# A change to a kernel

A Trainium2 kernel in Tile for eight cores. Each change is traced through the code before it is run; then its result is given, and at the end why.

## The inputs

From the reference program:

~~~python
D_MODEL = 1024
BATCH = 1
SEQ = 256
DEPTH = 2
N_MIXERS = 2
N_SELF_HEADS = 12
N_MEM_HEADS = 4
HEAD_DIM = 64
SELF_WIDTH = N_SELF_HEADS * HEAD_DIM
MEM_WIDTH = N_MEM_HEADS * HEAD_DIM
MIX_WIDTH = SELF_WIDTH + MEM_WIDTH
N_MEM = 256
D_FF = -(-8 * D_MODEL // (3 * 256)) * 256
FOX_Q_BLOCK = 128
MOBA_BLOCK = 256
MOBA_TOPK = 3
MOBA_Q_CHUNK = 32
N_FOX_LAYERS = (DEPTH + 1) // 2
N_MOBA_LAYERS = DEPTH // 2
FOX_PROJ = 3 * SELF_WIDTH + N_SELF_HEADS + MEM_WIDTH
MOBA_PROJ = 3 * SELF_WIDTH + MEM_WIDTH
NEG = -1e30
RMS_EPS = 1e-6
kernel_name = "hybrid_fox_moba_memory_trunk"
_drawn_inputs = setup_float32
def setup_float32(seed: int = 0) -> dict:
    key = jax.random.key(0)
    ks = jax.random.split(key, 14)
    f32 = jnp.float32
    x = jax.random.normal(ks[0], (BATCH, SEQ, D_MODEL), f32)
    mem = jax.random.normal(ks[1], (BATCH, N_MEM, D_MODEL), f32)
    norm_mix = 1.0 + 0.02 * jax.random.normal(ks[2], (DEPTH, D_MODEL), f32)
    norm_mem = 1.0 + 0.02 * jax.random.normal(ks[3], (DEPTH, D_MODEL), f32)
    norm_ffn = 1.0 + 0.02 * jax.random.normal(ks[4], (DEPTH, D_MODEL), f32)
    norm_final = 1.0 + 0.02 * jax.random.normal(ks[5], (D_MODEL,), f32)
    w_in_fox = jax.random.normal(ks[6], (N_FOX_LAYERS, D_MODEL, FOX_PROJ), f32) * D_MODEL ** -0.5
    b_fgate = jax.random.uniform(ks[7], (N_FOX_LAYERS, N_SELF_HEADS), f32, 1.0, 4.0)
    w_in_moba = jax.random.normal(ks[8], (N_MOBA_LAYERS, D_MODEL, MOBA_PROJ), f32) * D_MODEL ** -0.5
    w_mem_kv = jax.random.normal(ks[9], (DEPTH, D_MODEL, 2 * MEM_WIDTH), f32) * D_MODEL ** -0.5
    w_out = jax.random.normal(ks[10], (DEPTH, MIX_WIDTH, D_MODEL), f32) * MIX_WIDTH ** -0.5
    w_gate_up = jax.random.normal(ks[11], (DEPTH, D_MODEL, 2 * D_FF), f32) * D_MODEL ** -0.5
    w_down = jax.random.normal(ks[12], (DEPTH, D_FF, D_MODEL), f32) * D_FF ** -0.5
    return {"x": x, "mem": mem, "norm_mix": norm_mix, "norm_mem": norm_mem,
            "norm_ffn": norm_ffn, "norm_final": norm_final, "w_in_fox": w_in_fox,
            "b_fgate": b_fgate, "w_in_moba": w_in_moba, "w_mem_kv": w_mem_kv,
            "w_out": w_out, "w_gate_up": w_gate_up, "w_down": w_down}
def setup_float32(seed=0):
    import zlib
    import numpy as np
    out = dict(_drawn_inputs(seed))
    spreads = {}
    factors = {'norm_mix': 3.76, 'norm_mem': 8.0, 'norm_ffn': 2.828, 'norm_final': 2.701}
    for name, (base, spread) in spreads.items():
        noise = np.random.default_rng([zlib.crc32(name.encode()), seed]).standard_normal(out[name].shape)
        drawn = base * np.exp(spread * noise) if base else spread * noise
        out[name] = __import__('jax').numpy.asarray(drawn.astype(out[name].dtype))
    for name, factor in factors.items():
        out[name] = (out[name] * factor).astype(out[name].dtype)
    return out
def setup_inputs():
    return {k: jnp.asarray(v).astype(jnp.bfloat16) for k, v in setup_float32(0).items()}
~~~

## The kernel

This version passes the check below. Parts that the changes do not touch are left out, as marked.

~~~python
import numpy as np
from contextlib import ExitStack
from concourse import mybir, bass
GROUPS = [list(range(8))]
BF = mybir.dt.bfloat16
HF = mybir.dt.float16
F32 = mybir.dt.float32
A = mybir.AluOpType
AF = mybir.ActivationFunctionType
AX = mybir.AxisListType
ET = mybir.EngineType
FF = 352
# ... lines 13 to 43 left out
        self.name, self.eng, self.dur, self.fn = name, eng, dur, fn
        self.dep_names, self.alloc, self.free, self.xfer = list(deps), len(alloc), len(free), xfer
class Planner:
    def __init__(self, banks, tune, gates):
        self.ops, self.by, self.banks, self.tune, self.gates = [], {}, banks, tune, gates
    def op(self, name, eng, dur, fn, deps=(), alloc=(), free=(), xfer=None):
# ... lines 50 to 69 left out
    def plan(self):
# ... lines 71 to 80 left out
        while live:
# ... lines 82 to 109 left out
            for _ in range(o.alloc):
                bank_t.remove(min(bank_t))
            for _ in range(o.free):
                bank_t.append(o.end + 0.1)
            live.remove(o)
            if o.eng == "SP":
                sp_seq.pop(0)
            order.append(o)
            for u in o.users:
                u.left -= 1
                u.ready = max(u.ready, o.avail if o.xfer else o.end + _lat(o.eng, u.eng))
                if not u.left:
                    live.append(u)
# ... lines 123 to 175 stand in the diff
    out = outs[0][0]
    pid = nc.sync.partition_id()
    self_core = pid < 6
    pid_a = nc.scalar.partition_id()
    mem_core = pid_a > 5
    mem_sel = (pid + 2) >> 3
    ctab = nc.inline_tensor(_core_table(), name="core_table")
# ... lines 183 to 185 left out
    with ExitStack() as st:
# ... lines 187 to 190 left out
        wpp = st.enter_context(tc.psum_pool(name="warm", bufs=1))
        def ps(name, dtype=F32):
            return pp.tile([128, 512 if dtype == F32 else 1024], dtype, name=name, tag="ps")
        def W(name, shape, dtype=BF):
            return wp.tile(shape, dtype, name=name)
        def T(name, shape, dtype=F32):
            return tp.tile(shape, dtype, name=name)
# ... lines 198 to 208 left out
        st.enter_context(tc.manual_schedule(engines={ET.PE, ET.Activation, ET.DVE, ET.Pool, ET.SP}))
        def bcast(dst, src, **kw):
            s = sems.pop(0)
            inc = cc.remote_dma_broadcast_einops(dst, src, remote_sem=s, **kw)
            cc.wait_inc(s, inc, acquire=[dst])
# ... lines 214 to 217 left out
        kv_sb = W("kv_sb", [128, 2, 1024])
        gr = W("gr", [32, 128])
        ct = W("ct", [128, 4], F32)
        bfg = W("bfg", [128, 2])
        gfin = W("gfin", [128, 128])
        xc = W("xc", [128, 2, 128])
        wf = W("wf", [128, 8, 2])
        wq = [W(f"wq{l}", [128, 8, 128]) for l in range(2)]
        wk = [W(f"wk{l}", [128, 8, 128]) for l in range(2)]
        wv = [W(f"wv{l}", [128, 8, 128]) for l in range(2)]
        wo = [W(f"wo{l}", [128, 8, 128]) for l in range(2)]
        wg = [W(f"wg{l}", [128, 8, FF]) for l in range(2)]
        wu = [W(f"wu{l}", [128, 8, FF]) for l in range(2)]
# ... lines 231 to 234 left out
        ld = nc.sync.dma_start
        def rows2(a):
            return a.rearrange("(t p) d -> p t d", p=128)
        def wsrc(a, off, n, k0=0, kn=8):
# ... lines 239 to 246 left out
        def reads(tile, inst):
            for i in first_reader[tile.name]:
                dep(inst, i, "either load")
# ... lines 250 to 259 left out
        def load_gu(l, w, off, k0, kn):
            return [ld(out=w[l][:, k0:k0 + kn, :], in_=wsrc(ins["w_gate_up"][l], pid * FF + off, FF, k0, kn))]
        def load_d(l, part):
            if part < 2:
                return [ld(out=wda[l][:, part, :], in_=ins["w_down"][l, 128 * part:128 * part + 128, :])]
            return [ld(out=wdb[l][:], in_=ins["w_down"][l, 256:352, :])]
# ... lines 266 to 268 left out
        P = Planner(7, TUNE, GATES)
        V = {}
        P0 = P.op
        def load(name, fn, dur, deps=()):
            P0(name, "SP", 0.45, fn, deps=deps, xfer=(1.0, dur, 0.9))
        def bc(name, fn, dep_, dur=0.73):
            P0(name, "POOL", 0.06, fn, deps=[dep_], xfer=(0.42, dur, 0.35))
        identb = W("identb", [128, 128])
# ... lines 277 to 282 stand in the diff
        vpad = per("vpad", [128, 2, 192])
        vmem = [ap.tile([128, 2, 192], HF, name=f"vmem{t}") for t in range(2)]
        act = per("act", [128, 384])
        warm_ps = wpp.tile([128, 512], F32, name="warm_ps")
        gT = W("gT", [128, 32], F32)
        gkv = W("gkv", [128, 8], F32)
        nl0 = ap.tile([128, 2, 2], HF, name="nl0")
        nl1 = ap.tile([128, 2], HF, name="nl1")
        def warm(n):
            for _ in range(n):
                nc.tensor.matmul(warm_ps[:], lhsT=wsrc_t[:, 0:128], rhs=wsrc_t[:], start=True, stop=True)
        nc.vector.memset(gr[:], 0.0)
        nc.vector.memset(wsrc_t[:], 0.0)
        nc.gpsimd.memset(identb[:], 0.0)
        nc.gpsimd.affine_select(out=identb[:], in_=identb[:], compare_op=A.not_equal, fill=1.0,
                                base=0, pattern=[[-1, 128]], channel_multiplier=1)
# ... lines 299 to 304 stand in the diff
        nc.gpsimd.memset(M[:], 0.0)
        nc.gpsimd.affine_select(out=M[:], in_=M[:], compare_op=A.is_ge, fill=-1e30, base=0,
                                pattern=[[-1, 256]], channel_multiplier=1)
        P0("consts", "POOL", 3.6, lambda: None)
        def zero_pads():
            for t in range(2):
                nc.gpsimd.memset(vpad[0][t][:], 0.0)
            for t in range(2):
                for l in range(2):
                    nc.gpsimd.memset(act[l][t][:, FF:], 0.0)
# ... lines 315 to 317 left out
        P0("pid", "SP", 0.0, lambda: None)
        for t in range(2):
            load(f"x{t}", lambda t=t: ld(out=x_sb[:, t, :], in_=ins["x"][0, 128 * t:128 * t + 128, :]), 0.78)
        P0("pid_load", "SP", 0.95, lambda: None)
# ... lines 322 to 326 left out
        def small():
# ... lines 328 to 341 left out
        INST = {}
        def gload(name, fn, dur):
            def go():
                for i in fn():
                    dep(i, INST[GATES[name]], "after that step's instruction")
            load(name, go, dur)
        def m_(ssq, scale, eps, name):
            V[name + "_m"] = T(name + "_m", [128, 1])
            nc.vector.tensor_scalar(V[name + "_m"][:], V[ssq][:], scale / 1024, V[eps][:] if isinstance(eps, str) else eps,
                                    op0=A.mult, op1=A.add)
        def pow_(name):
            V[name] = ap.tile([128, 1], F32, name=name)
            nc.gpsimd.tensor_tensor(V[name][:], V[name + "_m"][:], neghalf[:], op=A.pow)
        def inv_sqrt(name, ssq, scale, eps, deps):
            P0(name + "_m", "DVE", 0.1, lambda: m_(ssq, scale, eps, name), deps=deps)
            P0(name, "POOL", 0.51, lambda: pow_(name), deps=[name + "_m"])
        xT = ap.tile([128, 8, 256], HF, name="xT")
        kvT = ap.tile([128, 8, 256], HF, name="kvT")
        memT = ap.tile([128, 8, 256], HF, name="memT")
        def square(name, src, t, eng):
            junk = T("junk", [128, 1024], BF)
            V[name] = ap.tile([128, 1], F32, name=name)
            if eng == "ACT":
                i = nc.scalar.activation(junk[:], src[:, t, :], AF.Square, accum_out=V[name][:])
            else:
# ... lines 367 to 411 stand in the diff
        def fps_f():
            V["fps"] = ps("fps")
            for t in range(2):
                for k in range(8):
                    nc.tensor.matmul(V["fps"][:, 2 * t:2 * t + 2], lhsT=xT[:, k, 128 * t:128 * t + 128], rhs=wf[:, k, :],
                                     start=(k == 0), stop=(k == 7))
        P0("fps", "PE", 0.4, fps_f, deps=XG + ["wf"], alloc=[1])
        def z_f():
            V["z"] = T("z", [128, 2, 2])
            nc.vector.tensor_tensor(V["z"][:], V["fps"][:, 0:4].rearrange("p (t h) -> p t h", t=2),
                                    bfg[:].unsqueeze(1).to_broadcast([128, 2, 2]), op=A.add)
        P0("z", "DVE", 0.08, z_f, deps=["fps", "bfg"], free=[1])
        def ln_f():
            az = T("az", [128, 2, 2])
            nc.scalar.activation(az[:], V["z"][:], AF.Abs)
            e = T("e", [128, 2, 2])
            nc.scalar.activation(e[:], az[:], AF.Exp, scale=-1.0)
# ... lines 429 to 431 left out
        def nl_f():
            nl = T("nl", [128, 2, 2])
# ... lines 434 to 436 left out
        sc, sc2, epss, epss4, xs = [], [], [], [], []
# ... lines 438 to 447 left out
        def ds_f(t):
            nc.vector.tensor_scalar(ds[t][:], identh[:], V[f"s{t}"][:], None, op0=A.mult)
        def xs_f(t):
            V[f"xs{t}"] = c = ap.tile([128, 128], HF, name=f"xs{t}")
            nc.gpsimd.tensor_scalar(c[:], xc[:, t, :], V[f"s{t}"][:], None, op0=A.mult)
        for t in range(2):
            inv_sqrt(f"s{t}", f"xssq{t}", 1.0, 1.0, [f"xsq{t}"])
            P0(f"scales{t}", "POOL", 0.9, lambda t=t: scales(t), deps=[f"s{t}"])
            P0(f"ds{t}", "DVE", 0.13, lambda t=t: ds_f(t), deps=[f"s{t}"])
            P0(f"xs{t}", "POOL", 0.58, lambda t=t: xs_f(t), deps=[f"s{t}", "xc"])
        def v3(p):
            return p.rearrange("p (h d) -> p h d", h=2)
        Q = [ap.tile([128, 256], HF, name=f"Q{l}") for l in range(2)]
        K = [ap.tile([128, 256], HF, name=f"K{l}") for l in range(2)]
        kmem = ap.tile([128, 256], HF, name="kmem")
        def wide(name, w, src):
            V[name] = p = ps(name)
            for k in range(8):
# ... lines 466 to 474 stand in the diff
            for t in range(2):
                for k in range(8):
                    i = nc.tensor.matmul(p[:, 128 * t:128 * t + 128], lhsT=src[:, k, 128 * t:128 * t + 128], rhs=w[:, k, :],
# ... lines 478 to 484 stand in the diff
        P0("v0", "DVE", 0.4, v0_f, deps=["vps", "zero_pads"], free=[1])
# ... lines 486 to 492 stand in the diff
                   deps=[f"mT{t}{part}"], free=[1])
        MG = [f"mG{t}{p}" for t in range(2) for p in "ab"]
        def bias(l, t):
            S = V[f"S{l}{t}"] = [ps(f"S{t}{h}") for h in range(2)]
            for h in range(2):
                s = S[h]
                def decay(j, cols, **kw):
                    src = nl0[:, j, h:h + 1] if l == 0 else nl1[:, h:h + 1]
                    nc.tensor.matmul(s[:, cols], lhsT=src.to_broadcast([128, 128]),
                                     rhs=U[:, 0:cols.stop - cols.start], **kw)
                if t == 0:
                    nc.tensor.matmul(s[:, 0:256], lhsT=identb[:], rhs=M[:], start=True, stop=False)
                    decay(0, slice(0, 128), start=False, stop=False)
                else:
                    decay(0, slice(0, 256), start=True, stop=False)
                    decay(1, slice(128, 256), start=False, stop=False)
                    nc.tensor.matmul(s[:, 128:256], lhsT=identb[:], rhs=M[:, 0:128], start=False, stop=False)
        def scores(l, t):
            S = V[f"S{l}{t}"]
            ts = slice(128 * t, 128 * t + 128)
            for h in range(2):
                hs = slice(64 * h, 64 * h + 64)
                if l == 1 and t == 0:
                    nc.tensor.matmul(S[h][:, 128:256], lhsT=Q[l][hs, ts], rhs=kmem[hs, 128:256], start=False, stop=False)
                    nc.tensor.matmul(S[h][:, 0:128], lhsT=Q[l][hs, ts], rhs=K[l][hs, 0:128], start=False, stop=True)
                else:
# ... lines 519 to 526 stand in the diff
            def ex(h):
# ... lines 528 to 534 stand in the diff
                nc.vector.reciprocal(rc[:], V["sm" + n][:])
                V["rc" + n] = T("rcx", [128, 2, 64], HF)
                nc.vector.tensor_copy(V["rc" + n][:], rc[:].unsqueeze(2).to_broadcast([128, 2, 64]))
            def tr(h):
                V[f"pt{n}{h}"] = ps("pT", HF)
                for b in range(2):
                    nc.tensor.transpose(V[f"pt{n}{h}"][:, 128 * b:128 * b + 128], V[f"pr{n}{h}"][:, 128 * b:128 * b + 128], identh[:])
            def cp(h):
                V[f"pts{n}{h}"] = T("pts", [128, 256], HF)
                (nc.vector.tensor_copy if h == 0 else nc.scalar.copy)(V[f"pts{n}{h}"][:], V[f"pt{n}{h}"][:, 0:256])
            def rb():
                V["rb" + n] = ps("rb")
                nc.tensor.matmul(V["rb" + n][:, 0:128], lhsT=V["rc" + n][:].rearrange("p h d -> p (h d)"),
                                 rhs=ds[t][:], start=True, stop=True)
            def rbs():
                V["rbs" + n] = T("rbs", [128, 128], HF)
# ... lines 551 to 563 left out
            for h in range(2):
# ... lines 565 to 568 left out
                P0(f"pv{n}{h}", "PE", 0.14, lambda h=h: pv(h), deps=[f"cp{n}{h}"] + vdeps + ([f"pv{n}0"] if h else []),
                   alloc=[1] if h == 0 else [])
            P0("rd" + n, "DVE", 0.28, rd, deps=[f"ex{n}0", f"ex{n}1"])
            P0("rb" + n, "PE", 0.07, rb, deps=["rd" + n, f"ds{t}"], alloc=[1])
            P0("rbs" + n, "DVE", 0.2, rbs, deps=["rb" + n], free=[1])
            P0("hpay" + n, "DVE", 0.2, ev, deps=[f"pv{n}1", "rbs" + n], free=[1])
            bc("hd" + n, lambda: bcast(hd_all[l][t][:], V["hpay" + n][:], repeat="R (a k) t -> S (R a) k t", sizes=dict(k=8)), "hpay" + n)
        def ssq_share(key, src, dep_, sall, sname):
            def sq():
                V["sq" + key] = T("sq", [128, 128], BF)
                nc.scalar.activation(V["sq" + key][:], V[src][:, 0:128], AF.Square)
            def mm():
                V["sqp" + key] = ps("sqps")
                nc.tensor.matmul(V["sqp" + key][:, 0:1], lhsT=V["sq" + key][:], rhs=onesb[:], start=True, stop=True)
            def cpy():
                V["sp" + key] = T("sp", [128, 1])
                INST["sp" + key] = nc.vector.tensor_copy(V["sp" + key][:], V["sqp" + key][:, 0:1])
            P0("sq" + key, "ACT", 0.2, sq, deps=[src, dep_])
            P0("sqp" + key, "PE", 0.03, mm, deps=["sq" + key], alloc=[1])
            P0("sp" + key, "DVE", 0.07, cpy, deps=["sqp" + key], free=[1])
# ... lines 589 to 598 stand in the diff
                nc.scalar.copy(V[name + "_hi"][:], V[src][:, 0:128])
            def lo():
                V[name + "_lo"] = ap.tile([128, 128], HF, name=name + "_lo")
                nc.vector.tensor_tensor(V[name + "_lo"][:], V[src][:, 0:128], V[name + "_hi"][:], op=A.subtract)
            P0(name + "_hi", "ACT", 0.16, hi, deps=dep_)
            P0(name, "DVE", 0.2, lo, deps=[name + "_hi"], free=[1])
        def carry(p, name, **kw):
            nc.tensor.matmul(p[:, 0:128], lhsT=identh[:], rhs=V[name + "_hi"][:], start=True, stop=False)
            nc.tensor.matmul(p[:, 0:128], lhsT=identh[:], rhs=V[name + "_lo"][:], start=False, stop=False)
        def attn_out(l, t):
            n = f"{l}{t}"
            def mm():
                V["wo" + n] = p = ps("wops")
                if l == 0:
                    nc.tensor.matmul(p[:, 0:128], lhsT=V[f"xs{t}"][:], rhs=identh[:], start=True, stop=False)
                else:
                    carry(p, f"h2{t}")
                for k in range(8):
                    nc.tensor.matmul(p[:, 0:128], lhsT=wo[l][:, k, :], rhs=hd_all[l][t][:, k, :], start=False, stop=(k == 7))
# ... lines 618 to 625 stand in the diff
            ssq_total("rh" + n, "s1a" + n, s1_all[l][t], 4.0, f"epssq{t}")
        def ffn(l, t):
            n = f"{l}{t}"
            def c_f():
                V["c" + n] = T("c", [128, 1])
                nc.vector.tensor_scalar(V["c" + n][:], V["rh" + n][:], V["rh" + n][:], V[f"sdbl{t}"][:], op0=A.mult, op1=A.mult)
            def gu(nm, w, c0, c1, o):
                if o == 0:
                    V[nm + n] = ps(nm)
                for k in range(8):
                    nc.tensor.matmul(V[nm + n][:, o:o + c1 - c0], lhsT=h1_all[l][t][:, k, :], rhs=w[l][:, k, c0:c1], start=(k == 0), stop=(k == 7))
            def th(i, src, w):
                V[f"th{n}{i}"] = T(f"th{i}", [128, w])
                INST[f"th{i}{n}"] = nc.scalar.activation(V[f"th{n}{i}"][:], V[src + n][:, 0:w], AF.Tanh, scale=V["rh" + n][:])
            def sg(i, src, w):
                V[f"sg{n}{i}"] = T(f"sg{i}", [128, w])
# ... lines 642 to 650 left out
            def cp(i):
                w = (256, 128)[i]
                V[f"aT{n}{i}"] = T(f"aT{i}", [128, w], HF)
                INST[f"aT{i}{n}"] = nc.vector.tensor_copy(V[f"aT{n}{i}"][:], V[f"aTp{n}{i}"][:, 0:w])
            def down(b, js):
                if "part" + n not in V:
                    V["part" + n] = ap.tile([128, 8, 128], HF, name="part" + n)
                ws = [(wda[l][:, 0, :], 128), (wda[l][:, 1, :], 128), (wdb[l][:, :], 96)]
                if 0 in js:
                    V[f"dp{n}{b}"] = ps("dps")
                for j in js:
                    w, m = ws[j]
                    nc.tensor.matmul(V[f"dp{n}{b}"][:], lhsT=V[f"aT{n}{j // 2}"][0:m, 128 * (j % 2):128 * (j % 2) + 128],
                                     rhs=w[0:m, 512 * b:512 * b + 512], start=(j == 0), stop=(j == 2))
            def dcp(b):
                INST[f"part{n}{b}"] = (nc.scalar.copy if b == 0 else nc.vector.tensor_copy)(
# ... lines 667 to 675 stand in the diff
            P0("th1" + n, "ACT", 0.23, lambda: th(1, "gu", 96), deps=["gu" + n, "rh" + n])
            P0("sg1" + n, "DVE", 0.17, lambda: sg(1, "gu", 96), deps=["th1" + n])
            P0("ac1" + n, "DVE", 0.24, lambda: ac(1, "gu", 128, 96), deps=["sg1" + n, "c" + n, "zero_pads"], free=[1])
            P0("aTp0" + n, "PE", 0.14, lambda: tr(0), deps=["ac0" + n], alloc=[1])
            P0("aT0" + n, "DVE", 0.2, lambda: cp(0), deps=["aTp0" + n], free=[1])
# ... lines 681 to 689 stand in the diff
        def sum0(t):
            n = f"0{t}"
            def mm():
                V[f"sum{t}"] = p = ps("sps")
                carry(p, "h1" + n)
                for k in range(8):
                    nc.tensor.matmul(p[:, 0:128], lhsT=pd_all[0][t][:, k, :], rhs=identh[:], start=False, stop=(k == 7))
            def pay():
# ... lines 698 to 704 stand in the diff
            ssq_total(f"r2{t}", f"s2a{t}", s2_all[0][t], 1.0, f"epss{t}")
        def proj1(t):
            aT = h2_all[0][t]
            ts = slice(128 * t, 128 * t + 128)
            def mm(j, w):
                V[f"p1{j}{t}"] = p = ps("p1" + j)
                for k in range(8):
                    nc.tensor.matmul(p[:, 0:128], lhsT=aT[:, k, :], rhs=w[:, k, :], start=(k == 0), stop=(k == 7))
            def scale(j):
                V[f"{j}s{t}"] = T(j + "s", [128, 128], HF)
                nc.scalar.activation(V[f"{j}s{t}"][:], V[f"p1{j}{t}"][:, 0:128], AF.Copy, scale=V[f"r2{t}"][:])
            def rs():
                V[f"rs{t}"] = T("rs", [128, 1])
                nc.vector.tensor_scalar(V[f"rs{t}"][:], V[f"r2{t}"][:], ct[:, 0:1], None, op0=A.mult)
# ... lines 719 to 722 left out
                V[f"{j}T{t}"] = ps(j + "T", HF)
# ... lines 724 to 733 left out
            P0(f"K1{t}", "DVE", 0.27, lambda: nc.vector.scalar_tensor_tensor(K[1][:, ts], V[f"kT{t}"][:, 0:128], ct[:, 0:1], kmem[:, ts],
                                                                          op0=A.mult, op1=A.add), deps=[f"kT{t}", "km"], free=[1])
        def final(t):
            n = f"1{t}"
            def mm():
                V[f"y{t}"] = p = ps("yps")
                nc.tensor.matmul(p[:, 0:128], lhsT=V["h1" + n + "_hi"][:], rhs=identh[:], start=True, stop=False)
                nc.tensor.matmul(p[:, 0:128], lhsT=V["h1" + n + "_lo"][:], rhs=identh[:], start=False, stop=False)
                for k in range(8):
                    nc.tensor.matmul(p[:, 0:128], lhsT=identh[:], rhs=pd_all[1][t][:, k, :], start=False, stop=(k == 7))
            def pay():
                V[f"payf{t}"] = T("pay", [128, 128], HF)
                nc.vector.tensor_tensor(V[f"payf{t}"][:], V[f"y{t}"][:, 0:128], gfin[:], op=A.mult)
            def sq():
                junk = T("junk2", [128, 128], BF)
                V[f"spf{t}"] = T("sp", [128, 1])
                nc.scalar.activation(junk[:], V[f"y{t}"][:, 0:128], AF.Square, accum_out=V[f"spf{t}"][:])
            def out_():
# ... lines 752 to 767 stand in the diff
        gload("wo1", lambda: load_o(1), 0.77)
        gload("gfin", lambda: [ld(out=gfin[:], in_=ins["norm_final"][:].unsqueeze(0).to_broadcast([128, 128]))], 0.18)
        gload("wg1a", lambda: load_gu(1, wg, 0, 0, 4), 1.1)
        gload("wg1b", lambda: load_gu(1, wg, 0, 4, 4), 1.1)
        gload("wu1a", lambda: load_gu(1, wu, 2816, 0, 4), 1.1)
        gload("wu1b", lambda: load_gu(1, wu, 2816, 4, 4), 1.1)
        for p_, d in enumerate((0.76, 0.79, 0.6)):
            gload("wd1" + "abc"[p_], lambda p_=p_: load_d(1, p_), d)
        BD = ["nl", "M", "consts"]
        attention(0, 0, ["Q0", "K0"], BD, ["v0"])
        attention(0, 1, ["Q0", "K0"], BD, ["v0"])
        attn_out(0, 0)
# ... lines 780 to 788 stand in the diff
        P0("vm", "DVE", 0.55, vm_f, deps=["vmps", "zero_pads"], free=[1])
        sum0(0)
        sum0(1)
        proj1(0)
        attention(1, 0, ["Q10", "K10"], ["p1k0"], ["v10", "vm"])
        proj1(1)
        attention(1, 1, ["Q11", "K11", "K10"], ["p1k1"], ["v10", "v11"])
        def tanh_set():
            nc.scalar.preload_act_table_set("exp_and_others")
        P0("tanh_set", "ACT", 1.3, tanh_set, deps=["ex001", "ex011", "hpay01"])
# ... lines 799 to 801 left out
        ffn(1, 1)
        final(0)
        final(1)
        order = P.plan()
        pe = 2.6
        for o in order:
# ... lines 808 to 813 stand in the diff
~~~

## The check

Each version is built for the chip and then run in the instruction-level simulator with its race detector on. The run must end, and the outputs must be finite and agree with the reference within bounds. A version can fail by a data race, a semaphore race, a deadlock, NaN or inf, wrong values, a read of memory that it has not written, or a refusal by the build. The simulator fills memory that was never written with NaN and refuses most reads of bytes that still belong to an earlier tile. Tile gives a tile its slot at its first write; tiles of one tag take their slots in the order in which the code first writes them, while other ready work may be reordered; a deadlock over slots is found when the kernel is built. The race detector takes semaphore waits and drains, with what follows from them, as order. Queue order serves between TensorE's matmuls and transposes, except in the row-tile case below; on another engine it does not order a compute instruction's write after an earlier compute instruction's read, whatever the distance. It also counts as data races, when nothing orders them, two engines on one PSUM bank and 32-partition quadrant, reads included; two matmuls from different row tiles of one tiling mode into one bank and quadrant; and two Pool instructions in which different Q7 cores both read or both write the same 16 partitions, the cores being counted from each operand's start partition. A wait on an engine's compute instruction covers its earlier compute instructions. Most reads of SBUF or PSUM bytes last written under another tensor's name are refused, padding included.

## Change 1, to the kernel above

~~~diff
--- before.py
+++ after.py
@@ -123,53 +123,11 @@
         assert len(order) == len(self.ops), "a step never became ready"
         order.sort(key=lambda o: o.start)
         return order
-TUNE = {
-    "hpay01": 99.0, "ex010": 43.3, "spa01": 75.3, "qT1": 1.9, "bias01": 44.1, "gu11": -17.3, "dq001": 28.9,
-    "ex001": 39.5, "cp011": 25.7, "p1k1": 20.6, "sqpa11": -34.8, "hd00": 28.5, "gu01": -20.5, "gu00": 14.7,
-    "dq100": 15.7, "aT010": -7.1, "dq000": 7.8, "vm": 21.2, "xn1": -8.1, "scores10": 13.4, "dq101": 15.9, "dp110": -1.4,
-    "dp001": 23.9, "aTp001": 17.8, "sqa11": -7.5, "mx010": 21.0, "p1q0": 9.8, "wu0b": 0.9, "s1_m": -22.5, "kr0_m": 15.2,
-    "s2a0": -13.0, "ac101": 15.5, "kps": 9.0, "kG0b": -4.2, "rh00_m": 2.0, "up10": -14.1, "pd10": 6.3, "kG1b": 6.0,
-    "spb1": -3.7, "xr0": -3.3, "dp101": 4.8, "part111": 8.0, "dq010": 1.8, "wo10": -9.9, "wo01": 10.8, "y1": -4.8,
-    "tr111": 6.2, "kr1_m": -9.4, "s2a1": -2.0, "kT1": 0.6, "payf1": 24.3, "ac011": -1.2, "aTp011": 21.5, "ex101": 12.6,
-    "wu1b": -0.6, "ds0": -8.7, "scales0": 1.0, "rf0_t": 11.4, "mx000": 22.7, "pid": 8.6, "h110": 15.3, "wg0b": -11.8,
-    "pv111": 6.1, "ds1": -6.7, "rb10": 8.8, "cp010": 12.6, "nl": -0.5, "vmps": -0.2, "rf1_t": 2.4, "mx011": 24.1,
-    "xT1a": -9.4, "K10": 13.3, "gp00": 8.1, "kn1": 9.2, "bias00": -2.1, "s1a00": 1.1, "rh00_t": 9.6, "y0": 2.2,
-    "xn0": -2.7, "store0": 6.3, "sqa01": 16.9, "part011": 3.3, "h101": 21.0, "spa10": 10.1, "sqpb0": 8.1, "h20": 6.7,
-    "K0": -1.6, "xT1b": 25.2, "gfin": -13.0, "rbs11": -6.8, "r21": -14.4, "aT001": 11.0, "dp011": 9.3, "small": 7.3,
-    "r21_t": 2.0, "part001": 6.4, "s1a01": 28.1, "rd01": 1.2, "pay01": 18.0, "h101_hi": 17.3, "mT1a": -3.9, "up11": 9.8,
-    "pd11": 10.7, "ex000": 2.1, "kr1": -2.3, "xG1a": 6.6, "gu10": 5.1, "part01": 10.3, "pay00": 15.4, "ex100": 7.4,
-    "pay10": -12.7, "rf1": 5.9, "part000": 4.8, "bias11": 1.1, "kT0b": 1.7, "sqpa10": -7.9, "wg1b": 9.2, "ln": -4.9,
-    "th011": 7.2, "sg110": -2.9, "part10": -2.2, "th000": 0.3, "scores11": -1.7, "mx110": -4.7, "ex110": -13.3,
-    "c11": -13.4, "th010": 20.9, "mG0a": 2.6, "rh10_m": 12.1, "K11": -10.8, "sqpa01": 18.3, "rh01_t": 20.6, "up00": 8.0,
-    "z": -5.4, "wu1a": 0.5, "part110": 7.0, "ks1": -3.7, "rb00": 5.1, "xs0": 2.2, "mG1b": -3.0, "v0": 5.7, "rd10": 22.9,
-    "rs0": -4.6, "rd11": -14.2, "h2a0": 0.3, "r20_m": -8.3, "ks0": 2.8, "sqf0": 11.2, "mx001": 6.9, "pv001": 3.2,
-    "sg011": -9.7, "wo00": 17.7, "wq1": 1.6, "kv": -6.6, "kT1a": -4.2, "wd0b": 7.2, "rb11": -9.9, "spa11": -12.6,
-    "rh11_m": -14.1, "rs1": -0.1, "aTp110": 3.5, "h1a00": 8.9, "c00": 11.2, "ac000": 7.2, "mT0b": 10.9, "cp100": -0.3,
-    "bfg": -7.1, "xsq0": -5.5, "hpay00": 2.3, "dp000": 13.5, "part00": 6.4, "wq0": 3.1, "part100": -2.5, "pv011": 11.8,
-    "sqb1": -14.4, "v11": -4.8, "h20_hi": 6.5, "store1": 1.6, "s0_m": -12.4, "tr000": 6.4, "sqa00": 2.3, "tr110": -10.6,
-    "h1a11": -8.8, "rh11_t": -7.8, "r20_t": -0.4, "aTp010": 1.4, "hd10": 8.9, "pay20": -3.7, "kG0a": 5.9, "rh10": -0.1,
-    "tr100": 4.2, "tr101": -0.4, "c10": 7.6, "sg111": 6.4, "rb01": 11.3, "sqpa00": 13.2, "pd00": -1.6, "ex111": -12.0,
-    "wo11": -6.7, "sqa10": -3.0, "tr001": 17.1, "qs0": 0.7, "fps": 3.6, "rd00": 4.5, "sg100": 7.8, "v10": -6.6,
-    "x1": 1.3, "dp100": 4.0, "wv1": -12.6, "wd0a": -2.5, "xT0a": 2.0, "sqb0": 8.1, "p1v0": -0.8, "qT0": -0.5,
-    "rf0_m": 2.3, "tr010": 11.8, "h110_hi": -9.1, "bias10": 1.7, "h1a10": 7.6, "p1v1": -3.4, "rbs00": 2.2,
-    "aTp000": 9.8, "aT100": 12.1, "pid_load": -2.9, "hpay11": -11.8, "wd0c": 9.2, "kT0a": 9.3, "xr1_m": -2.9,
-    "gp01": 5.2, "up01": 1.1, "th001": -1.1, "dq011": 4.4, "pd01": 8.1, "fa0": 2.3, "ac010": 2.7, "gp11": 0.8,
-    "dq110": -1.3, "dq111": 6.5, "wk0": -2.8, "sqpb1": -1.3, "h21": 1.5, "r21_m": -0.7, "p1q1": 4.6, "rf1_m": -1.3,
-    "cp000": 2.5, "cp101": 0.5, "aTp101": 2.7, "rbs10": 2.7, "hpay10": -4.6, "s1a10": -2.0, "mT0a": 0.3, "xG0a": -1.6,
-    "h100_hi": -1.3, "aT000": 2.9, "xsq1": -5.0, "wv0": 4.0, "th110": 3.6, "h100": 0.2, "qs1": -2.6, "pv000": 3.0,
-    "mx101": -0.4, "ac001": 2.1, "th101": -5.1, "Q11": 0.3, "kT1b": -2.8, "pay11": -4.2, "h111_hi": -15.6, "cp001": 1.0,
-    "h21_hi": -4.5, "xT0b": -1.9, "gps": -3.1, "ksq1": 1.0, "rh00": -1.9, "kr0": 0.4, "aT110": 6.9, "xG1b": -0.3,
-    "rh10_t": -0.1, "wo1": -0.2, "sg010": -0.1, "km": -0.3, "mx111": -7.2, "part010": 5.7, "s1": 0.6, "pv010": 6.3,
-    "tr011": 6.3, "hd01": 8.4, "rh01_m": 6.3, "rh01": 9.6, "c01": 6.3, "aTp100": 6.2, "spa00": 2.0, "th100": 1.8,
-    "ac100": 1.8, "cp110": -3.3, "cp111": -3.3, "h111": -3.3, "rf0": -4.5, "payf0": 1.9, "h1a01": 2.8, "sg001": 8.3,
-    "sg101": 3.2, "dp010": 3.2, "aT011": -0.9, "aT111": 2.0, "part11": -0.6, "tanh_set": 2.5, "x0": -3.9, "gp10": 1.6,
-    "wf": 1.4, "kG1a": 5.3, "fa1": 3.0, "mG1a": 3.1, "zero_pads": 1.0, "consts": 2.8, "ex011": 4.7, "rbs01": 1.3,
-    "fs1": -1.9, "wd1a": -2.5, "xs1": -4.0,
-}
+TUNE = {}
 GATES = {
-    "wd0a": "spa00", "wd0b": "pay01", "wd0c": "pay01", "wk1": "pay00", "wv1": "spa00", "wq1": "aT101", "wo1": "spb1",
-    "gfin": "spb0", "wg1a": "aT100", "wg1b": "hpay01", "wu1a": "th101", "wu1b": "part001", "wd1a": "pay10",
-    "wd1b": "aT101", "wd1c": "part000",
+    "wk1": "spa00", "wv1": "spa01", "wq1": "th001",
+    "wo1": "part000", "gfin": "part000", "wg1a": "spb0", "wg1b": "spb1", "wu1a": "spb1", "wu1b": "spb1",
+    "wd1a": "hpay11", "wd1b": "spa11", "wd1c": "spa11",
 }
 def kernel(tc, ins, outs):
     nc = tc.nc
@@ -277,6 +235,7 @@
         identh = W("identh", [128, 128], HF)
         neghalf = W("neghalf", [128, 1], F32)
         onesb = W("onesb", [128, 1])
+        ones8 = W("ones8", [128, 8], F32)
         wsrc_t = W("warm_src", [128, 512])
         U = W("U", [128, 256], HF)
         M = W("M", [128, 256])
@@ -299,6 +258,7 @@
         nc.vector.tensor_copy(identh[:], identb[:])
         nc.gpsimd.memset(neghalf[:], -0.5)
         nc.gpsimd.memset(onesb[:], 1.0)
+        nc.gpsimd.memset(ones8[:], 1.0)
         nc.gpsimd.memset(U[:], 1.0)
         nc.gpsimd.affine_select(out=U[:], in_=U[:], compare_op=A.is_ge, fill=0.0, base=0,
                                 pattern=[[1, 256]], channel_multiplier=-1)
@@ -367,45 +327,50 @@
                 i = nc.vector.tensor_tensor_reduce(junk[:], src[:, t, :], src[:, t, :], 1.0, 0.0, A.mult, A.add, V[name][:])
             if src is kv_sb:
                 reads(kv_sb, i)
-        def norm(name, src, t, r):
-            V[name] = ap.tile([128, 1024], HF, name=name)
-            nc.vector.tensor_scalar(V[name][:], src[:, t, :], V[r][:], None, op0=A.mult)
-        def turn(name, n, k0, kn):
-            V[name] = p = ps(name, HF)
+        dgr = {}
+        def diag(nm, t):
+            dgr[nm, t] = ap.tile([128, 128], HF, name=f"diag_{nm}{t}")
+            nc.vector.tensor_scalar(dgr[nm, t][:], identh[:], V[f"{nm}r{t}"][:], None, op0=A.mult)
+        def turn(name, src, t, nm, k0, kn):
+            V[name] = p = ps(name)
             for k in range(k0, k0 + kn):
-                nc.tensor.transpose(p[:, 128 * k:128 * k + 128], V[n][:, 128 * k:128 * k + 128], identh[:])
+                nc.tensor.matmul(p[:, 128 * (k - k0):128 * (k - k0) + 128], lhsT=src[:, t, 128 * k:128 * k + 128], rhs=dgr[nm, t][:],
+                                 start=True, stop=True)
         def gain_dve(name, dst, t, g, k0, kn):
             nc.vector.tensor_tensor(dst[:, k0:k0 + kn, 128 * t:128 * t + 128],
-                                    V[name][:].rearrange("p (k f) -> p k f", k=8)[:, k0:k0 + kn, :],
+                                    V[name][:].rearrange("p (k f) -> p k f", k=4)[:, 0:kn, :],
                                     g[:, k0:k0 + kn].unsqueeze(2).to_broadcast([128, kn, 128]), op=A.mult)
         def gain_act(name, dst, t, g, k0, kn):
             for k in range(k0, k0 + kn):
-                nc.scalar.activation(dst[:, k, 128 * t:128 * t + 128], V[name][:, 128 * k:128 * k + 128], AF.Copy, scale=g[:, k:k + 1])
+                nc.scalar.activation(dst[:, k, 128 * t:128 * t + 128], V[name][:, 128 * (k - k0):128 * (k - k0) + 128], AF.Copy,
+                                     scale=g[:, k:k + 1])
         def gps_t():
             V["gps"] = ps("gps", BF)
             nc.tensor.transpose(V["gps"][:, 0:32], gr[:], identb[0:32, 0:32])
         P0("gps", "PE", 0.03, gps_t, deps=["small", "consts"], alloc=["gps"])
+        P0("gT", "ACT", 0.13, lambda: nc.scalar.copy(gT[:], V["gps"][:, 0:32]), deps=["gps"], free=["gps"])
         def gkv_f():
-            nc.vector.tensor_copy(gT[:], V["gps"][:, 0:32])
             tg = T("tg", [128, 8])
-            nc.vector.tensor_scalar(tg[:], gT[:, 8:16], ct[:, 3:4], None, op0=A.mult)
-            nc.vector.scalar_tensor_tensor(gkv[:], gT[:, 0:8], ct[:, 0:1], tg[:], op0=A.mult, op1=A.add)
-            nc.vector.tensor_copy(nl1[:], ct[:, 1:3])
-        P0("gT", "DVE", 0.6, gkv_f, deps=["gps"], free=["gps"])
-        P0("M", "DVE", 0.2, lambda: nc.vector.tensor_scalar(M[:], M[:], ct[:, 0:1], None, op0=A.mult), deps=["small", "consts"])
+            nc.gpsimd.tensor_scalar(tg[:], gT[:, 8:16], ct[:, 3:4], None, op0=A.mult)
+            th_ = T("tgs", [128, 8])
+            nc.gpsimd.tensor_scalar(th_[:], gT[:, 0:8], ct[:, 0:1], None, op0=A.mult)
+            nc.gpsimd.tensor_tensor(gkv[:], tg[:], th_[:], op=A.add)
+            nc.gpsimd.tensor_copy(nl1[:], ct[:, 1:3])
+        P0("gkv", "POOL", 0.75, gkv_f, deps=["gT", "small"])
+        P0("M", "ACT", 0.33, lambda: nc.scalar.activation(M[:], M[:], AF.Copy, scale=ct[:, 0:1]), deps=["small", "consts"])
         for src, nm, dst, g, engs in ((x_sb, "x", xT, gT[:, 0:8], ("ACT", "DVE")), (kv_sb, "k", kvT, gkv, ("ACT", "ACT"))):
             for t in range(2):
                 P0(f"{nm}sq{t}", engs[t], 1.05 if engs[t] == "ACT" else 1.15,
                    lambda src=src, nm=nm, t=t, e=engs[t]: square(f"{nm}ssq{t}", src, t, e), deps=[f"x{t}" if nm == "x" else "kv"])
                 inv_sqrt(f"{nm}r{t}", f"{nm}ssq{t}", 1.0, EPS, [f"{nm}sq{t}"])
-                P0(f"{nm}n{t}", "DVE", 0.4, lambda src=src, nm=nm, t=t: norm(f"{nm}n{t}", src, t, f"{nm}r{t}"), deps=[f"{nm}r{t}"])
-                for part, eng, k0, kn in (("a", "DVE", 0, 5), ("b", "ACT", 5, 3)):
-                    P0(f"{nm}T{t}{part}", "PE", 0.066 * kn, lambda nm=nm, t=t, part=part, k0=k0, kn=kn:
-                       turn(f"{nm}T{t}{part}", f"{nm}n{t}", k0, kn), deps=[f"{nm}n{t}"], alloc=[1])
-                    P0(f"{nm}G{t}{part}", eng, 0.78 if eng == "DVE" else 0.77,
+                P0(f"{nm}n{t}", "DVE", 0.13, lambda nm=nm, t=t: diag(nm, t), deps=[f"{nm}r{t}"])
+                for part, eng, k0, kn in (("a", "DVE", 0, 4), ("b", "ACT", 4, 4)):
+                    P0(f"{nm}T{t}{part}", "PE", 0.066 * kn, lambda src=src, nm=nm, t=t, part=part, k0=k0, kn=kn:
+                       turn(f"{nm}T{t}{part}", src, t, nm, k0, kn), deps=[f"{nm}n{t}"], alloc=[1])
+                    P0(f"{nm}G{t}{part}", eng, 0.65 if eng == "DVE" else 1.02,
                        lambda nm=nm, t=t, part=part, k0=k0, kn=kn, dst=dst, g=g, eng=eng:
                        (gain_dve if eng == "DVE" else gain_act)(f"{nm}T{t}{part}", dst, t, g, k0, kn),
-                       deps=[f"{nm}T{t}{part}", "gT"], free=[1])
+                       deps=[f"{nm}T{t}{part}", "gT" if nm == "x" else "gkv"], free=[1])
         XG = [f"xG{t}{p}" for t in range(2) for p in "ab"]
         KG = [f"kG{t}{p}" for t in range(2) for p in "ab"]
         P0("zero_pads", "POOL", 2.4, zero_pads, deps=["kr1"])
@@ -466,9 +431,9 @@
                 i = nc.tensor.matmul(p[:, 0:256], lhsT=w[:, k, :], rhs=src[:, k, :], start=(k == 0), stop=(k == 7))
                 if k == 0 and w.name in first_reader:
                     reads(w, i)
-        P0("qps", "PE", 0.9, lambda: wide("qps", wq[0], xT), deps=XG + ["wq0"], alloc=[1])
+        P0("qps", "PE", 1.05, lambda: wide("qps", wq[0], xT), deps=XG + ["wq0"], alloc=[1])
         P0("Q0", "ACT", 0.27, lambda: nc.scalar.activation(Q[0][:], V["qps"][:, 0:256], AF.Copy, scale=0.125), deps=["qps"], free=[1])
-        P0("kps", "PE", 0.9, lambda: wide("kps", wk[0], kvT), deps=KG + ["wk0"], alloc=[1])
+        P0("kps", "PE", 1.05, lambda: wide("kps", wk[0], kvT), deps=KG + ["wk0"], alloc=[1])
         P0("K0", "DVE", 0.33, lambda: nc.vector.tensor_copy(K[0][:], V["kps"][:, 0:256]), deps=["kps"], free=[1])
         def vps(name, w, src):
             V[name] = p = ps(name)
@@ -478,7 +443,7 @@
                                          start=(k == 0), stop=(k == 7))
                     if t == 0 and k == 0:
                         reads(w, i)
-        P0("vps", "PE", 1.0, lambda: vps("vps", wv[0], kvT), deps=KG + ["wv0"], alloc=[1])
+        P0("vps", "PE", 1.06, lambda: vps("vps", wv[0], kvT), deps=KG + ["wv0"], alloc=[1])
         def v0_f():
             for t in range(2):
                 nc.vector.tensor_copy(vpad[0][t][:, :, 0:64], v3(V["vps"][:, 128 * t:128 * t + 128]))
@@ -486,7 +451,7 @@
         for t in range(2):
             for part, eng, k0, kn in (("a", "DVE", 0, 4), ("b", "ACT", 4, 4)):
                 P0(f"mT{t}{part}", "PE", 0.066 * kn, lambda t=t, part=part, k0=k0, kn=kn:
-                   turn(f"mT{t}{part}", f"kn{t}", k0, kn), deps=[f"kn{t}", "K0"], alloc=[1])
+                   turn(f"mT{t}{part}", kv_sb, t, "k", k0, kn), deps=[f"kn{t}", "K0"], alloc=[1])
                 P0(f"mG{t}{part}", eng, 0.65 if eng == "DVE" else 1.02,
                    lambda t=t, part=part, k0=k0, kn=kn, eng=eng:
                    (gain_dve if eng == "DVE" else gain_act)(f"mT{t}{part}", memT, t, gT[:, 16:24], k0, kn),
@@ -519,8 +484,8 @@
                     nc.tensor.matmul(S[h][:, 0:256], lhsT=Q[l][hs, ts], rhs=K[l][hs, 0:256], start=False, stop=True)
         def attention(l, t, qkdeps, biasdeps, vdeps):
             n = f"{l}{t}"
-            P0("bias" + n, "PE", 0.35 if t == 0 else 0.5, lambda: bias(l, t), deps=biasdeps, alloc=[1, 1])
-            P0("scores" + n, "PE", 0.35, lambda: scores(l, t), deps=["bias" + n] + qkdeps)
+            P0("bias" + n, "PE", 0.4 if t == 0 else 0.53, lambda: bias(l, t), deps=biasdeps, alloc=[1, 1])
+            P0("scores" + n, "PE", 0.37, lambda: scores(l, t), deps=["bias" + n] + qkdeps)
             def mx(h):
                 V[f"nm{n}{h}"] = T("nm", [128, 1])
                 nc.vector.tensor_reduce(V[f"nm{n}{h}"][:], V[f"S{n}"][h][:, 0:256], axis=AX.X, op=A.max, negate=True)
@@ -528,7 +493,7 @@
                 V[f"pr{n}{h}"] = T("pr", [128, 256], HF)
                 if "sm" + n not in V:
                     V["sm" + n] = T("sm", [128, 2])
-                nc.scalar.activation(V[f"pr{n}{h}"][:], V[f"S{n}"][h][:, 0:256], AF.Exp, bias=V[f"nm{n}{h}"][:],
+                INST[f"ex{n}{h}"] = nc.scalar.activation(V[f"pr{n}{h}"][:], V[f"S{n}"][h][:, 0:256], AF.Exp, bias=V[f"nm{n}{h}"][:],
                                      accum_out=V["sm" + n][:, h:h + 1])
             def rd():
                 rc = T("rc", [128, 2])
@@ -589,10 +554,12 @@
             bc(sname, lambda: gather(sall, V["sp" + key][:]), "sp" + key, dur=0.02)
         def ssq_total(name, sname, sall, scale, eps):
             def f():
-                V[name + "_t"] = T("stot", [128, 1])
-                nc.vector.tensor_reduce(V[name + "_t"][:], sall[:].rearrange("p r o -> p (r o)"), axis=AX.X, op=A.add)
-            P0(name + "_t", "DVE", 0.13, f, deps=[sname])
-            inv_sqrt(name, name + "_t", scale, eps, [name + "_t"])
+                junk = T("junk8", [128, 8])
+                V[name + "_m"] = T(name + "_m", [128, 1])
+                nc.vector.tensor_tensor_reduce(junk[:], sall[:].rearrange("p r o -> p (r o)"), ones8[:], scale / 1024, V[eps][:],
+                                               A.mult, A.add, V[name + "_m"][:])
+            P0(name + "_m", "DVE", 0.13, f, deps=[sname])
+            P0(name, "POOL", 0.51, lambda: pow_(name), deps=[name + "_m"])
         def keep(name, src, dep_):
             def hi():
                 V[name + "_hi"] = ap.tile([128, 128], HF, name=name + "_hi")
@@ -618,8 +585,8 @@
             def pay():
                 V["pay" + n] = T("pay", [128, 128], HF)
                 INST["pay" + n] = nc.vector.tensor_scalar(V["pay" + n][:], V["wo" + n][:, 0:128], gT[:, 24 + l:25 + l], None, op0=A.mult)
-            P0("wo" + n, "PE", 0.62, mm, deps=["hd" + n, f"wo{l}"] + ([f"xs{t}"] if l == 0 else [f"h2{t}"]), alloc=[1])
-            P0("pay" + n, "DVE", 0.2, pay, deps=["wo" + n])
+            P0("wo" + n, "PE", 0.6 if l == 0 else 0.66, mm, deps=["hd" + n, f"wo{l}"] + ([f"xs{t}"] if l == 0 else [f"h2{t}"]), alloc=[1])
+            P0("pay" + n, "DVE", 0.26, pay, deps=["wo" + n])
             bc("h1a" + n, lambda: gather(h1_all[l][t], V["pay" + n][:]), "pay" + n)
             ssq_share("a" + n, "wo" + n, "pay" + n, s1_all[l][t], "s1a" + n)
             keep("h1" + n, "wo" + n, ["sqa" + n])
@@ -667,9 +634,9 @@
                     V["part" + n][:, 4 * b:4 * b + 4, :], V[f"dp{n}{b}"][:].rearrange("p (c f) -> p c f", c=4))
             P0("c" + n, "DVE", 0.2, c_f, deps=["rh" + n, f"scales{t}"])
             wd_ = [f"wg{l}a", f"wg{l}b", f"wu{l}a", f"wu{l}b"]
-            P0("gp" + n, "PE", 0.98, lambda: gu("gp", wg, 0, 256, 0), deps=["h1a" + n] + wd_[:2], alloc=[1])
-            P0("up" + n, "PE", 0.98, lambda: gu("up", wu, 0, 256, 0), deps=["h1a" + n] + wd_[2:], alloc=[1])
-            P0("gu" + n, "PE", 0.85, lambda: (gu("gu", wg, 256, FF, 0), gu("gu", wu, 256, FF, 128)), deps=["h1a" + n] + wd_, alloc=[1])
+            P0("gp" + n, "PE", 1.05, lambda: gu("gp", wg, 0, 256, 0), deps=["h1a" + n] + wd_[:2], alloc=[1])
+            P0("up" + n, "PE", 1.05, lambda: gu("up", wu, 0, 256, 0), deps=["h1a" + n] + wd_[2:], alloc=[1])
+            P0("gu" + n, "PE", 0.79, lambda: (gu("gu", wg, 256, FF, 0), gu("gu", wu, 256, FF, 128)), deps=["h1a" + n] + wd_, alloc=[1])
             P0("th0" + n, "ACT", 0.36, lambda: th(0, "gp", 256), deps=["gp" + n, "rh" + n])
             P0("sg0" + n, "DVE", 0.35, lambda: sg(0, "gp", 256), deps=["th0" + n], free=[1])
             P0("ac0" + n, "DVE", 0.39, lambda: ac(0, "up", 0, 256), deps=["sg0" + n, "up" + n, "c" + n], free=[1])
@@ -681,9 +648,9 @@
             P0("aTp1" + n, "PE", 0.07, lambda: tr(1), deps=["ac1" + n], alloc=[1])
             P0("aT1" + n, "DVE", 0.14, lambda: cp(1), deps=["aTp1" + n], free=[1])
             for b in range(2):
-                P0(f"dq{n}{b}", "PE", 0.44, lambda b=b: down(b, (0, 1)), deps=["aT0" + n, f"wd{l}a", f"wd{l}b"], alloc=[1])
+                P0(f"dq{n}{b}", "PE", 0.527, lambda b=b: down(b, (0, 1)), deps=["aT0" + n, f"wd{l}a", f"wd{l}b"], alloc=[1])
             for b in range(2):
-                P0(f"dp{n}{b}", "PE", 0.22, lambda b=b: down(b, (2,)), deps=["aT1" + n, f"dq{n}{b}", f"wd{l}c"])
+                P0(f"dp{n}{b}", "PE", 0.263, lambda b=b: down(b, (2,)), deps=["aT1" + n, f"dq{n}{b}", f"wd{l}c"])
                 P0(f"part{n}{b}", "ACT" if b == 0 else "DVE", 0.48 if b == 0 else 0.6, lambda b=b: dcp(b), deps=[f"dp{n}{b}"], free=[1])
             P0("part" + n, "POOL", 0.0, lambda: None, deps=[f"part{n}0", f"part{n}1"])
             bc("pd" + n, lambda: bcast(pd_all[l][t][:], V["part" + n][:], rearrange="R p S f -> S p R f"), "part" + n)
@@ -698,7 +665,7 @@
                 V[f"pay2{t}"] = T("pay", [128, 128], HF)
                 INST[f"pay2{t}"] = nc.vector.tensor_scalar(V[f"pay2{t}"][:], V[f"sum{t}"][:, 0:128], gT[:, 26:27], None, op0=A.mult)
             P0(f"sum{t}", "PE", 0.65, mm, deps=["pd" + n, "h1" + n], alloc=[1])
-            P0(f"pay2{t}", "DVE", 0.2, pay, deps=[f"sum{t}"])
+            P0(f"pay2{t}", "DVE", 0.26, pay, deps=[f"sum{t}"])
             bc(f"h2a{t}", lambda: gather(h2_all[0][t], V[f"pay2{t}"][:]), f"pay2{t}")
             ssq_share(f"b{t}", f"sum{t}", f"pay2{t}", s2_all[0][t], f"s2a{t}")
             keep(f"h2{t}", f"sum{t}", [f"sqb{t}"])
@@ -752,16 +719,16 @@
                 y = ap.tile([128, 1024], BF, name=f"yo{t}")
                 V[f"yo{t}"] = y
                 nc.vector.tensor_scalar(y[:], h2_all[1][t][:].rearrange("p r f -> p (r f)"), V[f"rf{t}"][:], None, op0=A.mult)
-            P0(f"y{t}", "PE", 0.6, mm, deps=["pd" + n, "h1" + n], alloc=[1])
-            P0(f"payf{t}", "DVE", 0.2, pay, deps=[f"y{t}", "gfin"])
+            P0(f"y{t}", "PE", 0.66, mm, deps=["pd" + n, "h1" + n], alloc=[1])
+            P0(f"sqf{t}", "ACT", 0.26, sq, deps=[f"y{t}"])
+            P0(f"payf{t}", "DVE", 0.2, pay, deps=[f"y{t}", f"sqf{t}", "gfin"], free=[1])
             bc(f"fa{t}", lambda: gather(h2_all[1][t], V[f"payf{t}"][:]), f"payf{t}")
-            P0(f"sqf{t}", "ACT", 0.26, sq, deps=[f"y{t}", f"payf{t}"], free=[1])
             bc(f"fs{t}", lambda: gather(s2_all[1][t], V[f"spf{t}"][:]), f"sqf{t}", dur=0.02)
             ssq_total(f"rf{t}", f"fs{t}", s2_all[1][t], 1.0, f"epss{t}")
             P0(f"yo{t}", "DVE", 0.4, out_, deps=[f"rf{t}", f"fa{t}"])
             load(f"store{t}", lambda: ld(out=out[128 * t:128 * t + 128, :], in_=V[f"yo{t}"][:]), 0.76, deps=[f"yo{t}"])
         for p_, d in enumerate((0.76, 0.79, 0.6)):
-            gload("wd0" + "abc"[p_], lambda p_=p_: load_d(0, p_), d)
+            load("wd0" + "abc"[p_], lambda p_=p_: load_d(0, p_), d)
         gload("wk1", lambda: load_k(1), 1.46)
         gload("wv1", lambda: load_v(1), 1.46)
         gload("wq1", lambda: load_q(1), 1.46)
@@ -780,9 +747,9 @@
         attn_out(0, 1)
         ffn(0, 0)
         ffn(0, 1)
-        P0("kmps", "PE", 0.9, lambda: wide("kmps", wk[1], memT), deps=MG + ["wk1"], alloc=[1])
+        P0("kmps", "PE", 1.05, lambda: wide("kmps", wk[1], memT), deps=MG + ["wk1"], alloc=[1])
         P0("km", "DVE", 0.4, lambda: nc.vector.tensor_scalar(kmem[:], V["kmps"][:, 0:256], ct[:, 3:4], None, op0=A.mult), deps=["kmps"], free=[1])
-        P0("vmps", "PE", 1.0, lambda: vps("vmps", wv[1], memT), deps=MG + ["wv1"], alloc=[1])
+        P0("vmps", "PE", 1.06, lambda: vps("vmps", wv[1], memT), deps=MG + ["wv1"], alloc=[1])
         def vm_f():
             for t in range(2):
                 nc.vector.tensor_scalar(vmem[t][:, :, 0:64], v3(V["vmps"][:, 128 * t:128 * t + 128]), ct[:, 3:4], None, op0=A.mult)
@@ -808,6 +775,6 @@
             if o.eng == "PE":
                 gap = o.start - pe - 0.2
                 if gap > 0.2:
-                    warm(int(gap / 0.45))
+                    warm(int(gap / 0.25))
                 pe = o.end
             o.fn()
~~~

### Trace

1. The diff, in order.
 - `TUNE = {}` and a new `GATES`: issue order, and which step each gated load waits for. The `wd0*` entries are gone.
 - `ones8`: [128, 8] F32, set by a Pool memset.
 - `norm`/`turn` become `diag`/`turn`: fp16 diagonal tiles `diag_x0`..`diag_k1`; the transposes become matmuls into F32 tiles of tag `ps`; the gains index by `k - k0`, split 4/4.
 - `gT` moves to ACT, `gkv` and `nl1` to Pool (`tg` now on Pool, new tag `tgs`), the `M` scaling to ACT.
 - `mT*` reads `kv_sb` with the "k" diagonal.
 - `INST["ex.."]` is recorded.
 - `ssq_total` becomes one `tensor_tensor_reduce` with `V[eps][:]` as its start value.
 - `final`: `sqf` now precedes `payf`, which frees the bank.
 - `wd0*` uses `load`; durations change; `warm(int(gap / 0.25))`.

2. `turn` shapes. `p = ps(name)` gives [128, 512] F32, 2048 bytes, one bank. For part a, k = 0, 1, 3 write columns 0:128, 128:256, 384:512. For part b, k = 4, 5, 7 give k - k0 = 0, 1, 3 and the same columns. Nothing passes column 512, and all 512 are written before the gain reads. `gain_dve` splits 512 as k=4, f=128 and takes `0:kn` with kn = 4; its destination stays `k0:k0 + kn`. `gain_act` reads `128 * (k - k0)` and writes `dst[:, k, ...]`. Old part a used five blocks, new part a four, and part b takes the rest from 4, so all eight k are covered.

3. Do four `start=True` matmuls in one bank harm each other? The Trainium skill's PSUM page says that `first_mm` clears bits, not data, over the bank and written quadrants. Each block is one complete matmul and nothing is added later, so the three earlier blocks keep their data.

4. `turn` values. `lhsT.T @ rhs` with lhsT = src[token, d] and rhs = diag(r)[token, token] gives out[d, token] = src[token, d] * r[token], which is what the old normalise and transpose gave. The diagonal is `identh` times a [128, 1] F32 scalar, the form `ds_f` uses. r is near 1 (x and mem are standard normal), so fp16 costs about 2^-11; the off-diagonal products are 0 times finite. A bf16 stationary with an fp16 moving operand already occurs in `wide` (w BF, xT HF). Values hold.

5. Who orders PE's new raw read of `kv_sb` after either load? Only `square` calls `reads(kv_sb, i)`. For each t, the ACT square waits for the loads; `m_` on DVE reads `kssq`; `pow_` on Pool reads `kr_m`; `diag` on DVE reads `kr`; the matmul reads `dgr`. Every hop is a data dependency for which Tile makes a semaphore, so PE's read follows both loads transitively. `mT*` carries `kn{t}` and uses the same `dgr["k", t]`. For x the same chain or the load itself covers it. No later writer of `kv_sb` or `x_sb` is printed.

6. `gT` on ACT: the PSUM source is legal for ACT, output F32 in SBUF, and the bank is freed by that op. `gkv_f` on Pool touches only `gT`, `ct`, `tg`, `th_`, `gkv`, `nl1`, all SBUF, so the no-PSUM rule for Pool is met. All start at partition 0, so each Q7 core keeps its own 16 partitions. gkv = gT[8:16]*ct3 + gT[0:8]*ct0, as before. Is `nl1` written before `bias(1, t)` is issued, whose listed dep is only `p1k0`? p1k0 needs h2a0, hence hd00, scores00, K0, kps, KG and finally `gkv`. It is. The pay ops and `mG` reach `gT` likewise.

7. `M` on ACT: Copy with a [128, 1] scale, in place in bf16. -1e30 times 1 or 0 is finite, taking `ct[:, 0:1]` as the selector that the old line used. `attention(0, ...)` lists "M" in `BD`, so PE's read comes after.

8. `ssq_total`. The existing call `tensor_tensor_reduce(junk, src, src, 1.0, 0.0, A.mult, A.add, V[name])` fixes the positions: scale, then start value. New: sum(sall * 1) * scale/1024 + eps, equal to the old reduce plus `m_`. `sall` flattens to 8 columns, matching `ones8` [128, 8], which Pool memsets up front, and `junk8`. Does the fifth position take an AP? No printed line shows one, and the Trainium skill does not say for this instruction; it does say that the Vector engine reads [P, 1] scalars per partition. This stays a modest build risk. `pow_` then finds `V[name + "_m"]`, and the accumulator is F32.

9. Gates. Every `gload` name (wk1, wv1, wq1, wo1, gfin, wg1a/b, wu1a/b, wd1a/b/c) has a key. INST keys: spa00, spa01, spb0, spb1, spa11 from `cpy`; th001 from `th`; part000 from `dcp`. `hpay11` is set in a left-out line; the old table gated on `hpay01`, the same pattern.
 Can SP's order close a cycle? Printed order: wd0 (no gate), wk1, wv1, wq1, wo1, gfin, wg1, wu1, wd1. spb1 needs sum01, which needs wd0: earlier. hpay11 needs wk1, wv1, wq1: earlier. spa11 needs wo1: earlier. No gate needs wg1, wu1 or wd1, and the stores come last. Acyclic in that order.

10. `TUNE = {}`: the old table has no "gT", "M" or "spb0", so a missing name is already tolerated. The order changes, though. PSUM: a freeing op lets a bank go at `o.end + 0.1` and the order is sorted by start, so an allocator comes after its freer; the count is 7, plus one warm bank. The diag tiles replace larger ones: 4 × 256 bytes against 4 × 2048. Could another order fill a `tp` tag such as "pay" or "sp" and stall? The buffer count is left out; nothing printed makes a cycle.

11. `final`: y is allocated in `y{t}`, read by `sqf` on ACT, then by `payf` on DVE, which depends on `sqf` and frees. Both readers finish before the bank returns, and the two reads of one bank are ordered. Broadcast count and semaphore pops are unchanged and alike on all cores. Extra `warm` matmuls rewrite only `warm_ps`, which nobody reads.

12. Weighing. No certain fault was met. The riskiest new access is PE's direct read of `kv_sb`; it is closed by `reads(kv_sb, i)` in `square` through the chain to `dgr`. What remains is possible only: a slot stall under the untuned order, or a refusal of the AP start value. The forecast is that the version passes.

Verdict before the run: it passes the check (chance of passing: 77 in 100).

### Result

The version failed with a data race.

~~~text
concourse.bass_interp.WorkerRaceCondition: Worker process crashed during simulation: 1 (exit code 1), 2 (exit code 1), 3 (exit code 1), 4 (exit code 1), 5 (exit code 1), 6 (exit code 1)
Worker 1 raised bass_rust.RaceCondition: Single-core race (core 0)
READ(kv_sb_144) without proper synchronization with prior op WRITE(kv_sb_144) that updates DMAHW3_88 to 16, but this READ only waited on DMAHW3_88 >= 0. The prior op is SDMA packets on HWDGE queue of SP (qSPDynamicHW) engines 0,1,2,3,4,5,6,7,8,9,10,11,12,13,14,15 (#2 on engine 0).
Prior Instruction I-221 :  SP DMACopy out=[dt.bfloat16@kv_sb_144_set:[[2048, 128], [1024, 2], [1, 1024]], R64[SP_bcreg0_lo:SP_bcreg0_hi]] in=[dt.bfloat16@x_set:R[SP_tmp_2302][[1024, 128], [131072, 2], [1, 1024]], R64[SP_bcreg0_lo:SP_bcreg0_hi]] queue=qSPDynamicHW mode=Copy oob_is_err=False cce_op=AluOpType.bypass single_packet=False ant_dge_precooked=True  update:S[DMAHW3_88]+=16 layer=timed_kernel
Current Instruction I-1797 :  PE Ldweights wait:S[DMAHW6_88]>=16 in=[dt.bfloat16@kv_sb_144_set+512:[[2048, 128], [1, 128]]] tile_size=(128, 128) tile_position=(0, 0)  layer=timed_kernel
Prior Instruction Traceback:
File "kernel.py", line 780, in kernel
o.fn()
File "kernel.py", line 282, in <lambda>
load("kv", lambda: either(kv_sb, rows2(ins["x"][0]), rows2(ins["mem"][0])), 1.56)
File "kernel.py", line 200, in either
i = ld(out=tile[:], in_=src_self, cond=self_core)
Current Instruction Traceback:
File "kernel.py", line 780, in kernel
o.fn()
File "kernel.py", line 369, in <lambda>
turn(f"{nm}T{t}{part}", src, t, nm, k0, kn), deps=[f"{nm}n{t}"], alloc=[1])
~~~

## Trying a fix

Core 0's PE `Ldweights` I-1797 reads `kv_sb` at offset 512, issued from `turn`. It waits on DMAHW6_88 >= 16, likely the other load, but not on DMAHW3_88, which I-221, the `src_self` load in `either`, raises to 16. Step 5 fails on which instruction waits: `lhsT=src[...]` is loaded by a separate `Ldweights` that does not read `dgr`; only the later matmul does. Waiting on the diagonal therefore comes after the read. The change's direct read of `kv_sb` set this off. A repair must order PE's read after both loads, as `reads` does for `square`. In `turn` it serves both `kT*` and `mT*`, in any issue order; `x_sb` comes from plain loads. `wide` uses the same call with its weight as `lhsT`.

~~~diff
--- before.py
+++ after.py
@@ -335,6 +335,8 @@
             V[name] = p = ps(name)
             for k in range(k0, k0 + kn):
-                nc.tensor.matmul(p[:, 128 * (k - k0):128 * (k - k0) + 128], lhsT=src[:, t, 128 * k:128 * k + 128], rhs=dgr[nm, t][:],
-                                 start=True, stop=True)
+                i = nc.tensor.matmul(p[:, 128 * (k - k0):128 * (k - k0) + 128], lhsT=src[:, t, 128 * k:128 * k + 128], rhs=dgr[nm, t][:],
+                                     start=True, stop=True)
+                if src is kv_sb:
+                    reads(kv_sb, i)
         def gain_dve(name, dst, t, g, k0, kn):
             nc.vector.tensor_tensor(dst[:, k0:k0 + kn, 128 * t:128 * t + 128],
~~~

Each matmul that takes `kv_sb` as `lhsT` now depends on the load that its `Ldweights` missed. That the dependency reaches the `Ldweights`, not only the matmul, is likely: `wide` relies on it for a stationary weight in the passing version. No tile, bank or semaphore slot is added, and the loads precede these steps, so no cycle arises. Left are faults hidden behind the race: the `V[eps]` start value's arithmetic or the new order. Chance of passing: 82 in 100.

The patched version passed the check.

The run confirms that `reads(kv_sb, i)` in `turn` orders PE's read after the load that it missed; the patched version was not run on a chip. The fault is cured and the change kept whole. The call stands on every block, though the first one issued suffices, because later blocks follow on PE. What fills `wide`'s weights, what `first_reader` holds for `kv_sb`, how `dep` adds its order and what DMAHW6_88 counts rest on left-out lines.

## Why change 1 failed

The Trainium skill's TensorE page gives the deciding rule: a separate instruction, LDWEIGHTS, loads the stationary operand, so, unless the operands are float32 or float32r, an order carried only by that matmul's own `rhs` does not hold that load.

Before the change, `norm` read `kv_sb` on DVE in the instruction that also took `V[r][:]`, so the chain covered that read.

A chip may be exposed too: here the completion of one of the two `kv_sb` loads does not prove the other's.

The trace in hindsight. Step 5 put the right question, then closed it with "PE's read follows both loads transitively", taking the matmul as one instruction. The printed code gave a sign: `wide` and `vps` call `reads(w, i)` on PE for weights, while the new `turn` had no such call. Step 12 rested its pass on the same chain.

Step 6 gives `p1k0` as the listed dep of `bias(1, t)`; for t = 1 it is `p1k1`, which reaches `gkv` in the same way. Step 9 writes "sum01" for the step named `sum1`; the gate argument is unaffected. Step 8 left the AP as fifth argument of `tensor_tensor_reduce` as a build risk; the patched version keeps that call and passes, so the build accepts it.

To carry over. When a change makes a loaded tile that is not float32 or float32r the `lhsT` of a matmul, check what the LDWEIGHTS itself waits for; an order carried only by that matmul's own `rhs` does not protect it. Where a tile is filled by conditional loads with hand-added dependencies, look at each new direct reader for that call, or for another order that holds the reading instruction itself, as `norm` had.
